# A change to a kernel

A Trainium2 kernel in raw Bass. Each change is traced through the code before it is run; then its result is given, and at the end why.

## The inputs

From the reference program:

~~~python
D_MODEL = 1024
BATCH = 1
SEQ = 512
DEPTH = 1
DEC_BATCH = 8
DEC_SEQ = 1
PAST_LEN = 2048
PAGE_SIZE = 128
N_META = 16
HA = 8
DK_A = 128
DV_A = 128
D_A = HA * DV_A
D_QKV_A = 3 * D_A
CONV_W = 4
CHUNK = 64
HB = 8
DH_B = 128
D_B = HB * DH_B
Q_BLOCK = 128
SB_SCALE = DH_B ** -0.5
D_FF = (((8 * D_MODEL + 2) // 3 + 255) // 256) * 256
D_IN = D_QKV_A + D_A + 2 * HA + 3 * D_B + 2 * D_MODEL
EPS = 1e-6
F32 = jnp.float32
kernel_name = 'hybrid_gdn_stickbreaking_decode_step'
_drawn_inputs = setup_inputs
def setup_inputs(seed: int = 0) -> dict:
    key = jax.random.key(seed)
    ks = jax.random.split(key, 24)
    n_pages = PAST_LEN // PAGE_SIZE
    n_phys = (DEC_BATCH * n_pages * 5 + 3) // 4
    def nrm(k, shape, s):
        return jax.random.normal(k, shape, F32) * s
    page_table = jax.random.permutation(ks[6], n_phys)[:DEC_BATCH * n_pages].reshape(
        DEC_BATCH, n_pages).astype(jnp.int32)
    return {
        'x_prompt': nrm(ks[0], (BATCH, SEQ, D_MODEL), 1.0),
        'x_sample': nrm(ks[1], (DEC_BATCH, DEC_SEQ, D_MODEL), 1.0),
        'cache_k': nrm(ks[2], (DEPTH, n_phys, PAGE_SIZE, HB, DH_B), 1.0),
        'cache_v': nrm(ks[3], (DEPTH, n_phys, PAGE_SIZE, HB, DH_B), 1.0),
        'state_rec': nrm(ks[4], (DEPTH, DEC_BATCH, HA, DK_A, DV_A), 0.1),
        'state_conv': nrm(ks[5], (DEPTH, DEC_BATCH, CONV_W - 1, D_QKV_A), 1.0),
        'page_table': page_table,
        'meta_tokens': nrm(ks[7], (N_META, D_MODEL), 1.0),
        'norm_mix': 1.0 + nrm(ks[8], (DEPTH, D_MODEL), 0.01),
        'w_in': nrm(ks[9], (DEPTH, D_MODEL, D_IN), D_MODEL ** -0.5),
        'conv_w': nrm(ks[10], (DEPTH, CONV_W, D_QKV_A), CONV_W ** -0.5),
        'a_log': jnp.log(jax.random.uniform(ks[11], (DEPTH, HA), F32, 1.0, 16.0)),
        'dt_bias': -4.0 + nrm(ks[12], (DEPTH, HA), 0.5),
        'gdn_norm': 1.0 + nrm(ks[13], (DEPTH, DV_A), 0.01),
        'sb_bias': -6.0 + nrm(ks[21], (DEPTH, HB), 0.5),
        'w_pa': nrm(ks[14], (DEPTH, D_A, D_MODEL), D_A ** -0.5),
        'w_pb': nrm(ks[15], (DEPTH, D_B, D_MODEL), D_B ** -0.5),
        'w_o': nrm(ks[16], (DEPTH, D_MODEL, D_MODEL), D_MODEL ** -0.5),
        'norm_ffn': 1.0 + nrm(ks[17], (DEPTH, D_MODEL), 0.01),
        'w_ffn_in': nrm(ks[18], (DEPTH, D_MODEL, 2 * D_FF), D_MODEL ** -0.5),
        'w_ffn_out': nrm(ks[19], (DEPTH, D_FF, D_MODEL), D_FF ** -0.5),
        'norm_final': 1.0 + nrm(ks[20], (D_MODEL,), 0.01),
    }
def setup_inputs(seed=0):
    import zlib
    import numpy as np
    out = dict(_drawn_inputs(seed))
    spreads = {}
    factors = {'norm_mix': 3.907, 'gdn_norm': 8.0, 'sb_bias': 8.0, 'norm_ffn': 8.0, 'norm_final': 5.915}
    for name, (base, spread) in spreads.items():
        noise = np.random.default_rng([zlib.crc32(name.encode()), seed]).standard_normal(out[name].shape)
        drawn = base * np.exp(spread * noise) if base else spread * noise
        out[name] = __import__('jax').numpy.asarray(drawn.astype(out[name].dtype))
    for name, factor in factors.items():
        out[name] = (out[name] * factor).astype(out[name].dtype)
    return out
~~~

## The kernel

This version passes the check below. Parts that the changes do not touch are left out, as marked.

~~~python
from contextlib import ExitStack
import concourse.bass as bass
from concourse import mybir
F32 = mybir.dt.float32
F32R = mybir.dt.float32r
I32 = mybir.dt.int32
ALU = mybir.AluOpType
ACT = mybir.ActivationFunctionType
AX = mybir.AxisListType
P = 128
D = 1024
KT = D // P
META, SEQ, DB = 16, 512, 8
LP = META + SEQ
TOKENS = LP + DB
HALF = TOKENS // 2
KEPT = TOKENS - META
TT = 5
LAST = TOKENS - 4 * P
LASTP = LP - 4 * P
H = 8
PAGES, PAGE = 16, 128
CW = 4
D_FF = 2816
FT = D_FF // P
SCALE = float(P) ** -0.5
EPS = 1e-6
NQKV = 24
SEGS = 9
RING = 4
CONSTS = 6
# ... lines 32 to 38 stand in the diff
    for name, col in SEG_W:
# ... lines 40 to 47 left out
T_AB, T_Q, T_SEG = 0, 1, 9
T_PB = T_SEG + SEGS * KT
T_O = T_PB + KT
# ... lines 51 to 58 stand in the diff
    return "act"
READ_COUNT = []
for _t in range(TILES):
    READ_COUNT.append(sum(reader(u) == reader(_t) for u in range(_t + 1)))
# ... lines 63 to 66 left out
def piece_of(t):
    return t if t < T_FO else T_FO + 3 * (t - T_FO)
# ... lines 69 to 83 left out
_n = 0
# ... lines 85 to 88 left out
for (_s, _q), _pages in K_PAGES.items():
# ... lines 90 to 92 left out
    elif _s != "att":
        _half, _t = (len(_pages) + 1) // 2, max(KT * 2, KT * _s + 2 * _q - 1)
        K_ISSUE[_t // KT, _t % KT] = K_ISSUE.get((_t // KT, _t % KT), []) + _pages[:_half]
        K_ISSUE[_s, 2 * _q] = K_ISSUE.get((_s, 2 * _q), []) + _pages[_half:]
CONV_ORDER = [*range(H, 2 * H), *range(0, H), *range(2 * H, 3 * H)]
INVERT_AT = {(4, 0): range(0, 9), (4, 1): range(9, 20), (4, 2): range(20, 31)}
# ... lines 99 to 121 stand in the diff
    return sum(quad_ring(m) == quad_ring(n) for m in range(n + 1))
def quad_before(n):
    return max((m for m in range(n) if quad_ring(m) == quad_ring(n)), default=None)
# ... lines 125 to 136 stand in the diff
def fr(v):
    return v.bitcast(F32R)
def build(nc, io):
    with ExitStack() as ctx:
# ... lines 141 to 146 left out
        def sem(name):
            return ctx.enter_context(nc.semaphore(name))
        ps = ctx.enter_context(nc.psum_tensor("ps", [P, 8, 512], F32))
        xn, xn2 = twins("xn", [P, KT, TOKENS])
        obT, obT2 = twins("obT", [P, H, TOKENS])
        wring, wring2 = twins("wring", [P, RING, KT * P])
        kring, kring2 = twins("kring", [P, RING, D])
        vring, vring2 = twins("vring", [P, RING, D])
        qv, qv2 = twins("qv", [P, 4, D])
        qbc, qbc2 = qv[:, 0:2, :], qv2[:, 0:2, :]
        vacc, vacc2 = qv[:, 2:4, :], qv2[:, 2:4, :]
        rows, rows2 = twins("rows", [P, D])
# ... lines 159 to 164 left out
        ident = sb("ident", [P, P])
# ... lines 166 to 169 left out
        lvl, lvl2 = twins("lvl", [P, 7, P])
        selv = sb("selv", [P, H])
        qdram = nc.dram_tensor("qdram", [DB, D], F32).ap()
        cols = sb("cols", [P, 32])
# ... lines 174 to 181 left out
        R, R2 = twins("R", [P, 21056])
        def at(o, *shape):
            n = 1
            for s in shape:
                n *= s
            v = R[:, o:o + n]
            if len(shape) == 2:
                v = v.rearrange("p (a b) -> p a b", a=shape[0])
            return v
        A8 = KT * TOKENS
# ... lines 192 to 209 left out
        cT = at(0, NQKV, TOKENS)
        oaT = at(0, H, TOKENS)
# ... lines 212 to 219 left out
        lsmall = lvl[:, 0:5, :].rearrange("p a n -> p (a n)")
# ... lines 221 to 227 left out
        gm, QL, DC, O, osq = slot(6), slot(7), [in_heads(qbc, 0), slot(2)], in_heads(qbc, 1), slot(3)
        vnb, S = in_heads(vacc, 0), in_heads(vacc, 1)
        Tm = [in_heads(vring, 2), in_heads(vring, 0)]
# ... lines 231 to 237 stand in the diff
        xdram = [nc.dram_tensor(f"xdram{i}", [P, 1024], F32).ap() for i in range(2)]
        a4dram = nc.dram_tensor("a4dram", [H, 256], F32).ap()
# ... lines 240 to 270 stand in the diff
        onr = small[:, 10, :]
        srow = sb("srow", [1, P])
        dsm = sb("dsm", [P, 10, 64])
        krow, vrow = rows[64:P, 0:P], rows[64:P, P:2 * P]
# ... lines 275 to 289 left out
        w_used = sem("w_used")
        act_read = sem("act_read")
        dve_read = sem("dve_read")
# ... lines 293 to 298 left out
        va_c = sem("va_c")
# ... lines 300 to 302 left out
        v_sum, ob_s = sem("v_sum"), sem("ob_s")
        tok_t, tok_a, tok_d = sem("tok_t"), sem("tok_a"), sem("tok_d")
        k_out, v_out, c_out, r_out, y_out = [sem("k_out0"), sem("k_out1")], sem("v_out"), sem("c_out"), sem("r_out"), sem("y_out")
        s_s, s_z, s_abs, s_exp, s_ln, s_sp = (sem(n) for n in ("s_s", "s_z", "s_abs", "s_exp", "s_ln", "s_sp"))
        s_msp, s_c, s_arg, s_marg, s_w, s_av, s_o = (sem(n) for n in ("s_msp", "s_c", "s_arg", "s_marg", "s_w", "s_av", "s_o"))
# ... lines 308 to 321 left out
        g_pe, g_act, g_dve, g_pool = (sem(n) for n in ("g_pe", "g_act", "g_dve", "g_pool"))
        t_in = [sem(f"t_in{i}") for i in range(4)]
# ... lines 324 to 330 stand in the diff
            return 16 * (n // RING + 1)
        pieces = weight_pieces()
        def done(t):
            return piece_of(t) + (3 if t >= T_FO else 1)
        def wait_read(eng, t):
            eng.wait_ge(act_read if reader(t) == "act" else dve_read, READ_COUNT[t])
        def w_load(sp, p):
            name, col, k0, k1, n = pieces[p]
            if p >= RING:
                sp.wait_ge(w_used, p - RING + 1)
            dst = wring[:, p % RING, :].rearrange("p (k n) -> p k n", k=KT)[:, 0:k1 - k0, 0:n]
            src = io[name][k0 * P:k1 * P, col:col + n].rearrange("(k p) n -> p k n", p=P)
            sp.dma_start(dst, src).then_inc(w_in_slot[p % RING], 16)
        def split_hi(act, t):
# ... lines 345 to 366 stand in the diff
            return ps[0:m, 2 * (t % 2):2 * (t % 2) + 2, 0:half_of(t)]
        def kept(v):
            return v[:, META:TOKENS]
        def halves(v):
            return v.rearrange("p (a b) -> p a b", a=2)
        def per_head(v, n):
            return v.unsqueeze(2).to_broadcast([v.shape[0], v.shape[1], n])
# ... lines 374 to 419 left out
        def _(sp):
# ... lines 421 to 447 left out
            def k_page(b, p):
# ... lines 449 to 452 left out
                sp.dma_start(kring[:, n % RING:n % RING + 1, :],
                             io["cache_k"][bass.ds(row, 1), :, :].rearrange("a p n -> p a n"))\
                  .then_inc(k_in[n % RING], 16)
                if p == 6 and b + 1 < DB:
                    spread_q(b + 1)
            def spread_q(b):
                if b >= 2:
                    sp.wait_ge(k_used, PAGES * (b - 1))
                sp.dma_start(qbc[:, b % 2, :], qdram[b:b + 1, :].to_broadcast([P, D])).then_inc(qb_in[b % 2], 16)
            def v_quad(n):
# ... lines 463 to 471 stand in the diff
                    sp.dma_start(ring[:, i:i + 1, :], io["cache_v"][bass.ds(row, 1), :, :].rearrange("a p n -> p a n"))\
# ... lines 473 to 539 left out
            for s in range(SEGS):
                for j in range(KT):
# ... lines 542 to 552 left out
                        decay_dma()
# ... lines 554 to 559 stand in the diff
                    for n in QUAD_ISSUE.get(t, ()):
# ... lines 561 to 572 left out
                if s == 1:
                    for i in range(2 * H):
                        for b, p in K_PAGES["att", i]:
# ... lines 576 to 581 stand in the diff
                    last_inverse()
                    get_inverse(3)
                if s == 4:
# ... lines 585 to 592 stand in the diff
            for t in range(TT):
                sp.wait_ge(tok_a, 2 * TT + t + 1)
                sp.wait_ge(tok_d, 2 * TT + t + 1)
                if t < 4:
                    sp.dma_start(io["y_prompt"][t * P:(t + 1) * P, :], ytok[:, t, :]).then_inc(y_out, 16)
                else:
                    sp.dma_start(io["y_sample"], ytok[0:DB, 4, :]).then_inc(y_out, 16)
# ... lines 600 to 606 left out
        def _(pe):
            mm, tr = nc.tensor.matmul, nc.tensor.transpose
# ... lines 609 to 630 left out
            def tile(t, src, ready=False):
                if t >= 2:
                    wait_read(pe, t - 2)
                m, k, n_k = pieces[piece_of(t)][4], 0, FT if t >= T_FO else KT
                a, n = first_token(t), half_of(t)
                for p in range(piece_of(t), done(t)):
                    pe.wait_ge(w_in_slot[p % RING], slot_value(p))
                    for kk in range(pieces[p][3] - pieces[p][2]):
                        if ready:
                            pe.wait_ge(xn_ready, kk + 1)
                        for i in range(2):
                            last = mm(ps[0:m, 2 * (t % 2) + i, 0:n], w_block(p, kk),
                                      src[:, k, a + i * n:a + i * n + n], start=(k == 0), stop=(k == n_k - 1))
                        k += 1
                    last.then_inc(w_used, 1)
            def tile_split(t, hi, lo, ready=None):
                if t >= 2:
                    wait_read(pe, t - 2)
# ... lines 649 to 663 stand in the diff
                    last.then_inc(w_used, 1)
            def cumulate(b):
# ... lines 666 to 671 left out
                mm(ps[:, 4, 0:P - H], ones[:, :], dsuf[:, 1, H:P], start=False, stop=True).then_inc(d_cum, 1)
# ... lines 673 to 687 left out
            def sum_v(b):
                pe.wait_ge(va_c, b - V_EARLY + 1)
                if b > V_EARLY:
                    pe.wait_ge(ob_s, b - V_EARLY)
# ... lines 692 to 698 stand in the diff
                    pe.wait_ge(tok_a, i - 1)
# ... lines 700 to 964 left out
            def sampled_step(j):
# ... lines 966 to 976 left out
                if j == 2:
                    pe.wait_ge(t_dve, T_VN + 1)
                    tr(ps[0:64, 4, P:2 * P], dsm[:, 3, :], ident[:, :])
                    tr(ps[0:64, 4, 2 * P:3 * P], dsm[:, 1, :], ident[:, :]).then_inc(t_pe, 1)
                    pe.wait_ge(t_dve, T_OSQ)
                    mm(ps[:, 5, 64:128], ones[:, :], dsm[:, 6, :], start=True, stop=True).then_inc(t_pe, 1)
                if j >= 4:
                    j -= 4
                    pe.wait_ge(t_act, 2)
                    pe.wait_ge(t_pool, j + 1)
                    pe.wait_ge(t_dve, T_ROWS)
                    for i in range(4):
# ... lines 989 to 996 stand in the diff
            transpose_x(0, xs0, xs0[:, 4, :])
            pe.wait_ge(par_in, 16 * 8)
            tr(ps[:, 6, 0:25], prow[0:25, :], ident[0:25, 0:25])
            tr(ps[:, 6, P:P + 96], crow[0:96, :], ident[0:96, 0:96]).then_inc(par_t, 1)
# ... lines 1001 to 1009 left out
            wait_read(pe, T_SEG - 1)
            pe.wait_ge(cb_c, 2)
            for h in range(H):
                m = tr(ps[0:DB, 6 + h // 4, (h % 4) * P:(h % 4) * P + P], qbT[:, h, LP:TOKENS], ident[:, :])
            m.then_inc(qr_t, 1)
# ... lines 1015 to 1028 stand in the diff
                        sum_v(SUM_V_AT[s * KT + j])
                    if (s, j) in SUMS_AT:
                        cumulate(SUMS_AT[s, j])
                    if s * KT + j in QUAD_AT:
                        for n in QUAD_AT[s * KT + j]:
# ... lines 1034 to 1066 left out
                if s == 4:
                    wait_read(pe, T_SEG + 5 * KT - 2)
                    wait_read(pe, T_SEG + 5 * KT - 1)
# ... lines 1070 to 1077 stand in the diff
            pe.wait_ge(xt_a, 2 * KT)
# ... lines 1079 to 1084 left out
            pe.wait_ge(a_lo, 2 * KT + FT)
# ... lines 1086 to 1093 left out
        def _(act):
# ... lines 1095 to 1123 left out
            def weights(b):
                act.wait_ge(d_arg, b + 1)
# ... lines 1126 to 1137 stand in the diff
                nc.scalar.copy(dst[0:n, 0:512], ps[0:n, 2 * (i % 2), :]).then_inc(tok_a, 1)
# ... lines 1139 to 1226 left out
            def chunks():
# ... lines 1228 to 1250 left out
                for c in range(TT):
# ... lines 1252 to 1260 left out
                    for g in G2:
                        after("pe", c, "vn", g)
                        nc.scalar.copy(vnb[0:n, 4 * g:4 * g + 4, :], wide(4 + g, c, P)).then_inc(g_act, 1)
                    if c + 1 < TT:
                        decay_columns(c + 1)
                    after("dve", c, "ms")
# ... lines 1267 to 1272 stand in the diff
                           ps[:, 6 + g, 0:4 * n].rearrange("p (h j) -> p h j", h=4), ACT.Copy,
                           scale=cols[:, 24:25]).then_inc(g_act, 1)
# ... lines 1275 to 1279 left out
            def sampled_out():
                act.wait_ge(t_dve, T_ON)
# ... lines 1282 to 1295 left out
            for s in range(SEGS):
                for j in range(KT):
# ... lines 1298 to 1306 left out
                    elif s in (2, 3, 4):
# ... lines 1308 to 1345 left out
                            q_square(2 * n - 33)
                        if n == 22:
                            q_rows()
# ... lines 1349 to 1358 stand in the diff
                        sampled_out()
                    if s * KT + j in SUM_V_AT:
                        put_o(SUM_V_AT[s * KT + j])
                    if s * KT + j in LAST_QUAD:
                        put_v(LAST_QUAD[s * KT + j])
# ... lines 1364 to 1369 left out
                if s == 4:
# ... lines 1371 to 1378 stand in the diff
            copy_x(1, hT)
            def h_there(base):
                def wait(k):
                    act.wait_ge(dve_read, base + k + 1)
# ... lines 1383 to 1407 left out
        def _(dve):
# ... lines 1409 to 1414 left out
            def normalise(u, src, w0, rs):
                dve.wait_ge(sq_used, KT * (u + 1))
                a = META if u else 0
                rs = rs[:, a:TOKENS]
# ... lines 1419 to 1421 left out
                v.reciprocal(rs, rs).then_inc(rc_ready, 1)
# ... lines 1423 to 1429 stand in the diff
                if u == 1:
                    act_lo(dve, 2 * KT - 1, x_hi[KT - 1], x_full[KT - 1], x_lo[KT - 1])
            def k_page(b, p):
                n = b * PAGES + p
                dve.wait_ge(k_in[n % RING], slot_value(n))
# ... lines 1435 to 1450 left out
            def chain_sp(b):
                dve.wait_ge(d_ln, b + 1)
                if b >= 1:
                    dve.wait_ge(d_cum, b)
                v.scalar_tensor_tensor(dsp[:, :], dz[:, b % 4, :], 0.0, de[:, :], ALU.max, ALU.add)\
                    .then_inc(d_sp, 1)
                dve.wait_ge(d_sp, b + 1)
                src = dsp[:, :]
                for i, step in enumerate((H, 2 * H, 4 * H, 8 * H)):
                    dst = dsuf[:, i % 2, :]
                    v.tensor_copy(dst[:, P - step:P], src[:, P - step:P])
                    v.tensor_tensor(dst[:, 0:P - step], src[:, 0:P - step], src[:, step:P], ALU.add).then_inc(d_suf, 1)
                    dve.wait_ge(d_suf, 4 * b + i + 1)
                    src = dst
            def chain_arg(b):
                dve.wait_ge(d_cum, b + 1)
                v.tensor_tensor(dz[:, b % 4, :], dz[:, b % 4, :], ps[:, 4, 0:P], ALU.subtract).then_inc(d_arg, 1)
# ... lines 1468 to 1600 left out
            def chunks():
# ... lines 1602 to 1653 left out
                for c in range(TT):
# ... lines 1655 to 1699 left out
                    v.tensor_tensor(O[0:n, :, :], O[0:n, :, :], per_head(onr[0:n, 2 * H:3 * H], P), ALU.mult)\
# ... lines 1701 to 1706 stand in the diff
                    ins.then_inc(t_dve, 1)
                    count[0] += 1
                    dve.wait_ge(t_dve, count[0])
                def bh(x):
                    return x.rearrange("p (b h) -> p b h", h=H)
# ... lines 1712 to 1719 stand in the diff
                step(v.tensor_tensor(bh(t1), of(2), bh(t1), ALU.subtract))
                step(v.tensor_tensor(vn, t1, be, ALU.mult))
                step(v.tensor_tensor(t2, sqk[:, :, 0], eg, ALU.mult))
# ... lines 1723 to 1735 stand in the diff
                            r = 16 * j + 4 * i + r4
                            m = v.scalar_tensor_tensor(st[:, r, :], st[:, r, :], eg[:, r:r + 1],
                                                       ps[:, 4 + i % 2, r4 * P:r4 * P + P], ALU.mult, ALU.add)
                        m.then_inc(t_dve, 1)
# ... lines 1740 to 1756 left out
            v.memset(R[:, 2 * A8:2 * A8 + P], 0.0).then_inc(kpad, 1)
            dve.wait_ge(qr_t, 1)
# ... lines 1759 to 1765 stand in the diff
# ... lines 1766 to 1769 left out
                for q in range(4):
# ... lines 1771 to 1777 left out
# ... lines 1778 to 1792 stand in the diff
# ... lines 1793 to 1806 left out
                if s == 4:
# ... lines 1808 to 1810 left out
                    for i in range(6):
                        dve.wait_ge(co_t, i + 1)
# ... lines 1813 to 1825 stand in the diff
                    split_lo(dve, T_O)
            act_lo(dve, KT - 1, m_hi[KT - 1], m_full[KT - 1], m_lo[KT - 1])
            split_lo(dve, T_O + 1)
# ... lines 1829 to 1838 left out
            for n in range(FT + 1):
                if n < FT:
                    split_lo(dve, T_FI + 2 * n + 2)
                    if n < FT - 1:
                        split_lo(dve, T_FI + 2 * n + 3)
                if n >= 1:
                    act_lo(dve, 2 * KT + n - 1, h_hi[n - 1], h_full[n - 1], h_lo[n - 1])
# ... lines 1846 to 1852 stand in the diff
                dve.wait_ge(w_used, done(T_FO + n))
                v.tensor_tensor(halves(kept(hT[:, n, :])), halves(kept(hT[:, n, :])), pair(T_FO + n), ALU.add)\
                    .then_inc(dve_read, 1)
                if n + 2 < KT:
                    split_lo(dve, T_FO + n + 2)
            dve.wait_ge(dve_read, READ_COUNT[T_FO + KT - 1])
# ... lines 1859 to 1862 left out
        def _(pool):
            g_ = nc.gpsimd
# ... lines 1865 to 1986 left out
            for c in range(TT):
# ... lines 1988 to 2000 left out
                g_.tensor_tensor(osq[0:n, :, :], O[0:n, :, :], O[0:n, :, :], ALU.mult).then_inc(g_pool, 1)
# ... lines 2002 to 2004 left out
            def masked_rows(j):
# ... lines 2006 to 2023 stand in the diff
AB_X, AB_G, AB_B, AB_END, AB_DEND = 4, 6, 5, 10, 6
N_ROWS, N_END = 3, 13
T_VN, T_OSQ, T_ROWS, T_ON, T_S0 = 5, 9, 11, 13, 13
# ... lines 2027 to 2039 left out
def kernel(**inputs):
# ... lines 2041 to 2045 left out
    for name, shape in _VIEWS.items():
        a = _np.ascontiguousarray(inputs[name]).reshape(shape)
        arrays[f"in_{name}"] = a
        io[name] = nc.dram_tensor(f"in_{name}", shape, mybir.dt.from_np(a.dtype), kind="ExternalInput").ap()
    io["state_conv3"] = io["state_conv"].rearrange("(b i) n -> b i n", i=3)
    for name, shape, _ in _OUTS:
        io[name] = nc.dram_tensor(f"out_{name}", shape, F32, kind="ExternalOutput").ap()
# ... lines 2053 to 2055 left out
~~~

## The check

Each version is built for the chip and then run in the instruction-level simulator with its race detector on. The run must end, and the outputs must be finite and agree with the reference within bounds. A version can fail by a data race, a semaphore race, a deadlock, NaN or inf, wrong values, a read of memory that it has not written, or a refusal by the build. The simulator fills memory that was never written with NaN and refuses most reads of bytes that still belong to an earlier tile.

## Change 1, to the kernel above

~~~diff
--- before.py
+++ after.py
@@ -32,7 +32,7 @@
 NEG = -1.0e30
 C_QKV, C_Z, C_AB, C_Q, C_K, C_V, C_GA, C_GB = 0, 3072, 4096, 4112, 5136, 6160, 7184, 8208
 SEG_W = [("w_in", C_K), ("w_in", C_V), ("w_in", C_QKV + D), ("w_in", C_QKV), ("w_in", C_QKV + 2 * D),
-         ("w_in", C_Z), ("w_in", C_GA), ("w_pa", 0), ("w_in", C_GB)]
+         ("w_in", C_Z), ("w_in", C_GA), ("w_in", C_GB), ("w_pa", 0)]
 def weight_pieces():
     out = [("w_in", C_AB, 0, KT, 2 * H)]
     out += [("w_in", C_Q + P * n, 0, KT, P) for n in range(KT)]
@@ -51,8 +51,9 @@
 T_FI = T_O + KT
 T_FO = T_FI + 2 * FT
 TILES = T_FO + KT
+FIRST_SPLIT = T_SEG + 5 * KT
 def reader(t):
-    if T_SEG + 7 * KT <= t < T_SEG + 8 * KT or T_PB <= t < T_FI or t >= T_FO:
+    if T_SEG + 8 * KT <= t < T_FI or t >= T_FO:
         return "dve"
     if T_FI <= t < T_FO:
         return "act" if (t - T_FI) % 2 == 0 else "dve"
@@ -99,23 +100,23 @@
 KN_SS = {**{h: h + 1 for h in range(H)}, H: H + 1}
 def conv_at(u):
     return T_SEG + 2 * KT + u
-SOFT_AT = {(0, 5): 0, (1, 4): 1, (2, 0): 2, (2, 3): 3, (2, 7): 4, (6, 0): 5, (6, 4): 6, (8, 0): 7}
-SUMS_AT = {(0, 6): 0, (1, 5): 1, (2, 0): 2, (2, 5): 3, (3, 1): 4, (6, 0): 5, (6, 5): 6, (8, 0): 7}
-WEIGHT_AT = {(1, 1): 0, (1, 7): 1, (2, 1): 2, (2, 7): 3, (3, 3): 4, (6, 1): 5, (6, 6): 6, (8, 1): 7}
-SP_AT = {(0, 3): 0, (1, 2): 1, (2, 0): 2, (2, 2): 3, (3, 0): 4, (6, 0): 5, (6, 2): 6, (8, 0): 7}
-ARG_AT = {(1, 0): 0, (1, 3): 1, (2, 0): 2, (2, 3): 3, (3, 1): 4, (6, 0): 5, (6, 2): 6, (8, 0): 7}
+SOFT_AT = {(0, 5): 0, (1, 4): 1, (2, 0): 2, (2, 3): 3, (2, 7): 4, (6, 0): 5, (6, 4): 6, (7, 2): 7}
+SUMS_AT = {(0, 6): 0, (1, 5): 1, (2, 0): 2, (2, 5): 3, (3, 1): 4, (6, 0): 5, (6, 4): 6, (7, 2): 7}
+WEIGHT_AT = {(1, 1): 0, (1, 7): 1, (2, 1): 2, (2, 7): 3, (3, 3): 4, (6, 2): 5, (6, 6): 6, (7, 4): 7}
+SP_AT = {(0, 3): 0, (1, 2): 1, (2, 0): 2, (2, 2): 3, (3, 0): 4}
+SP_TILE = {(6, 0): 5, (6, 4): 6, (7, 2): 7}
+ARG_AT = {(1, 0): 0, (1, 3): 1, (2, 0): 2, (2, 3): 3, (3, 1): 4}
+ARG_TILE = {(6, 1): 5, (6, 5): 6, (7, 3): 7}
 QUADS = 4
 V_EARLY = 0
-QUAD_TILES = [8 * 5 + 2, 8 * 5 + 4, 8 * 5 + 6]
-QUAD_TILES += sorted([*range(8 * 6, 8 * 8 + 7), *range(8 * 6 + 2, 8 * 8 + 7, 4)])
+QUAD_TILES = [41, 42, 43, 44, 44, 45, 45, 46, 46, 47] + [i for i in range(8 * 6, 8 * 8 + 7) if i != 8 * 7 + 3]
 QUAD_AT = {}
 for _n, _t in enumerate(QUAD_TILES):
     QUAD_AT.setdefault(_t, []).append(_n)
 N_HALF = 2 * V_EARLY * QUADS
 N_QUAD = (DB - V_EARLY) * QUADS
-FIRST_LATE = 3
 def quad_ring(n):
-    return 1 if n < FIRST_LATE else (n - FIRST_LATE) % 2
+    return n % 2
 def quad_of(n):
     return V_EARLY + n // QUADS, n % QUADS
 def quad_use(n):
@@ -125,12 +126,7 @@
 QUAD_ISSUE = {}
 for _n in range(N_QUAD):
     _m = quad_before(_n)
-    if _n == 0:
-        _t = 8 * 5
-    elif _n == FIRST_LATE:
-        _t = 8 * 6
-    else:
-        _t = QUAD_TILES[_m] + 1
+    _t = 8 * 5 if _m is None else QUAD_TILES[_m] + 1
     QUAD_ISSUE.setdefault(max(_t, max(QUAD_ISSUE, default=0)), []).append(_n)
 LAST_QUAD = {QUAD_TILES[n]: quad_of(n)[0] for n in range(QUADS - 1, N_QUAD, QUADS)}
 SUM_V_AT = {t + 1: b for t, b in LAST_QUAD.items()}
@@ -231,7 +227,7 @@
         Um = [in_heads(vring, 3), in_heads(vring, 1)]
         U4 = lsmall[:, 0:P].rearrange("p (h j) -> p h j", h=H)
         vflat = vring[:, 2:4, :].rearrange("p a n -> p (a n)")
-        ztmp = vflat[:, 0:2 * TOKENS].rearrange("p (a t) -> p a t", a=2)
+        ztmp = vacc[:, 1, :].rearrange("p (a t) -> p a t", a=2)
         vhalf = qv[:, 2:4, :].rearrange("p a n -> p (a n)")[:, SB_ALL:SB_ALL + 512]
         qsq = [vacc[:, :, :].rearrange("p a n -> p (a n)")[:, LP * i:LP * i + LP] for i in range(3)]
         adram = nc.dram_tensor("adram", [P, 1024], F32).ap()
@@ -240,31 +236,41 @@
         x4dram = nc.dram_tensor("x4dram", [H, 256], F32).ap()
         cvt = vacc[:, 1, 64:64 + NQKV * DB].rearrange("p (n b) -> p n b", b=DB)
         st = at(G0, 64, P)
-        ksel = vring[64:P, 0:2, :].rearrange("p a (r j) -> p (a r) j", r=8)
-        sgA = at(A8, KT, TOKENS)
-        sgB = at(2 * A8, KT, TOKENS)
-        mT = at(3 * A8, KT, TOKENS)
-        hT = at(0, KT, TOKENS)
-        xs1, xs1_end = at(A8, TT - 1, D), at(4 * A8 + 2 * TOKENS, D)
-        hid = at(A8, FT, TOKENS)
-        gtmp = at(A8 + FT * TOKENS, 2, TOKENS)
+        def masked_keys(a):
+            return cT[64:P, 2 * H + a, 0:512].rearrange("p (r j) -> p r j", r=4)
+        obdram = nc.dram_tensor("obdram", [P, H, 512], F32).ap()
+        obR = at(A8, H, TOKENS)
+        sgA = at(2 * A8, KT, TOKENS)
+        sgB = at(3 * A8, KT, TOKENS)
+        mT = sgA
+        hT = at(A8, KT, TOKENS)
+        xs1, xs1_end = at(0, TT - 1, D), at(4 * A8 + 2 * TOKENS, D)
+        gtmp = at(0, 2, TOKENS)
         sq1 = at(3 * A8 + TT * D, 2, TOKENS)
         rstd1 = at(3 * A8 + TT * D + 2 * TOKENS, TOKENS)
-        ytok = at(A8, TT, D)
-        whi, wlo = vring2, wring2
+        ytok = at(2 * A8, TT, D)
+        def w_high(p, n):
+            return qbc2[:, p % 2, 0:n] if p < T_O else vring2[:, p % RING, 0:n]
+        wlo = wring2
         def flat(buf):
             return buf[:, :, :].rearrange("p a n -> p (a n)")
         def cut(buf, n, o=0):
             return [buf[:, o + i * TOKENS:o + (i + 1) * TOKENS] for i in range(n)]
         def low_parts(ob, r, k, q, va, lv, ro):
-            return (cut(r, KT, 3 * A8), cut(flat(ob), KT),
-                    cut(flat(k), 7) + cut(r, 7, A8 + (FT + 2) * TOKENS) + cut(flat(q), 3) + cut(flat(va), 3)
-                    + cut(flat(lv), 1) + cut(ro, 1))
-        m_full, x_full, h_full = low_parts(obT, R, kring, qbc, vacc, lvl, rows)
-        m_lo, x_lo, h_lo = low_parts(obT2, R2, kring2, qbc2, vacc2, lvl2, rows2)
-        m_hi = cut(flat(kring2), 7) + cut(flat(qbc2), 1)
-        x_hi = cut(flat(xn2), KT)
-        h_hi = cut(R2, FT, A8)
+            return (cut(r, KT, 2 * A8), cut(flat(ob), KT),
+                    cut(flat(k), 7) + cut(r, 6, 2 * TOKENS) + cut(r, 1, 2 * A8 + FT * TOKENS) + cut(flat(q), 3)
+                    + cut(flat(va), 3) + cut(flat(lv), 1) + cut(ro, 1))
+        def kept_all(views):
+            return [v[:, META:TOKENS] for v in views]
+        m_full, x_full, h_full = (kept_all(v) for v in low_parts(obT, R, kring, qbc, vacc, lvl, rows))
+        m_lo, x_lo, h_lo = (kept_all(v) for v in low_parts(obT2, R2, kring2, qbc2, vacc2, lvl2, rows2))
+        m_hi = kept_all(cut(flat(kring2), 7) + cut(flat(qbc2), 1))
+        x_hi = kept_all(cut(flat(xn2), KT))
+        h_hi = kept_all(cut(R2, FT, 2 * A8))
+        n_full, n_hi, n_lo = (kept_all(cut(flat(b), KT)) for b in (xn, obT2, xn2))
+        oa_full, oa_lo = kept_all(cut(R, KT)), kept_all(cut(R2, KT))
+        oa_hi = [R2[:, 4 * A8 + KEPT * i:4 * A8 + KEPT * i + KEPT] for i in range(7)] + [flat(lvl2)[:, 0:KEPT]]
+        ob_full, ob_hi, ob_lo = kept_all(cut(R, KT, A8)), kept_all(cut(flat(obT2), KT)), kept_all(cut(R2, KT, A8))
         sq2, rstd2 = obT[:, 0:2, :], obT[:, 2, :]
         small = sb("small", [P, 11, 40])
         gt, bt, gP, eG, eR, eL, nbG, tmp1, tmp2, eal = (small[:, i, :] for i in range(10))
@@ -324,7 +330,8 @@
         t_pe, t_dve, t_act, t_pool = (sem(n) for n in ("t_pe", "t_dve", "t_act", "t_pool"))
         z_done, zs_done = sem("z_done"), sem("zs_done")
         zs_cp = sem("zs_cp")
-        zsv = vflat[:, 2 * D - H * DB:2 * D].rearrange("p (h b) -> p h b", h=H)
+        zsv = lsmall[:, 560:560 + H * DB].rearrange("p (h b) -> p h b", h=H)
+        g_hi, g_lo, ob_out, ob_in = sem("g_hi"), sem("g_lo"), sem("ob_out"), sem("ob_in")
         w_hi, w_lo = sem("w_hi"), sem("w_lo")
         a_full, a_hi, a_lo = sem("a_full"), sem("a_hi"), sem("a_lo")
         def slot_value(n):
@@ -345,22 +352,31 @@
             for p in range(piece_of(t), done(t)):
                 n = (pieces[p][3] - pieces[p][2]) * P
                 act.wait_ge(w_in_slot[p % RING], slot_value(p))
-                nc.scalar.activation(fr(whi[:, p % RING, 0:n]), wring[:, p % RING, 0:n], ACT.Copy).then_inc(w_hi, 1)
+                if FIRST_SPLIT + 2 <= p < T_O:
+                    act.wait_ge(w_used, p - 1)
+                nc.scalar.activation(fr(w_high(p, n)), wring[:, p % RING, 0:n], ACT.Copy).then_inc(w_hi, 1)
         def split_lo(dve, t):
             for p in range(piece_of(t), done(t)):
                 n = (pieces[p][3] - pieces[p][2]) * P
-                dve.wait_ge(w_hi, p - piece_of(T_O) + 1)
-                nc.vector.tensor_tensor(fr(wlo[:, p % RING, 0:n]), wring[:, p % RING, 0:n], whi[:, p % RING, 0:n],
+                dve.wait_ge(w_hi, p - FIRST_SPLIT + 1)
+                nc.vector.tensor_tensor(fr(wlo[:, p % RING, 0:n]), wring[:, p % RING, 0:n], w_high(p, n),
                                         ALU.subtract).then_inc(w_lo, 1)
         def act_hi(act, i, dst, src):
             if i < 2 * KT:
                 act.wait_ge(a_full, i + 1)
             else:
                 act.wait_ge(dve_read, READ_COUNT[T_FI + 2 * (i - 2 * KT) + 1])
-            nc.scalar.activation(fr(kept(dst)), kept(src), ACT.Copy).then_inc(a_hi, 1)
+            nc.scalar.activation(fr(dst), src, ACT.Copy).then_inc(a_hi, 1)
         def act_lo(dve, i, hi, full, lo):
             dve.wait_ge(a_hi, i + 1)
-            nc.vector.tensor_tensor(fr(kept(lo)), kept(full), kept(hi), ALU.subtract).then_inc(a_lo, 1)
+            nc.vector.tensor_tensor(fr(lo), full, hi, ALU.subtract).then_inc(a_lo, 1)
+        def gate_hi(dst, src):
+            nc.scalar.activation(fr(dst), src, ACT.Copy).then_inc(g_hi, 1)
+        def gate_lo(dve, i, hi, full, lo):
+            dve.wait_ge(g_hi, i + 1)
+            nc.vector.tensor_tensor(fr(lo), full, hi, ALU.subtract).then_inc(g_lo, 1)
+        def sampled_columns(views):
+            return [v[:, KEPT - DB:KEPT] for v in views]
         def w_block(p, k):
             return wring[:, p % RING, :].rearrange("p (k n) -> p k n", k=KT)[:, k, 0:pieces[p][4]]
         def pair(t, m=P):
@@ -463,9 +479,6 @@
                 b, g = quad_of(n)
                 if quad_before(n) is not None:
                     sp.wait_ge(v_used, quad_before(n) + 1)
-                if n == FIRST_LATE:
-                    sp.wait_ge(zs_done, 1)
-                    sp.wait_ge(t_dve, T_S0 + 16)
                 ring = (vring, kring)[quad_ring(n)]
                 for i in range(4):
                     row = page_row(b, 4 * g + i)
@@ -554,6 +567,7 @@
                     if s == 6 and j == 0:
                         for i in range(4):
                             store_states(i)
+                        sp.dma_start(obR[:, :, META:LP], obdram[:, :, :]).then_inc(ob_in, 16)
                     if s < 2:
                         for b, p in K_ISSUE[s, j]:
                             k_page(b, p)
@@ -576,6 +590,9 @@
                             k_page(b, p)
                         if i == 0:
                             store_kv()
+                if s == 1:
+                    sp.wait_ge(s_o, H)
+                    sp.dma_start(obdram[:, :, :], obT[:, :, META:LP]).then_inc(ob_out, 16)
                 if s == 4:
                     get_inverse(1)
                     get_inverse(2)
@@ -585,8 +602,7 @@
                     gdn_dma()
             for p in range(T_SEG + SEGS * KT + 3, T_O):
                 w_load(sp, p)
-            sp.wait_ge(r_out, 16 * 5)
-            wait_read(sp, T_SEG + 8 * KT - 1)
+            sp.wait_ge(w_used, done(T_SEG + 9 * KT - 1))
             load_x_again()
             for p in range(T_O, len(pieces)):
                 w_load(sp, p)
@@ -649,15 +665,14 @@
                 k, n_k = 0, FT if t >= T_FO else KT
                 n = half_of(t)
                 for p in range(piece_of(t), done(t)):
-                    pe.wait_ge(w_lo, p - piece_of(T_O) + 1)
+                    pe.wait_ge(w_lo, p - FIRST_SPLIT + 1)
                     for kk in range(pieces[p][3] - pieces[p][2]):
-                        w_h, w_l = (b[:, p % RING, kk * P:kk * P + P] for b in (whi, wlo))
+                        w_h, w_l = w_high(p, KT * P)[:, kk * P:kk * P + P], wlo[:, p % RING, kk * P:kk * P + P]
                         if ready is not None:
                             pe.wait_ge(a_lo, ready + k + 1)
                         for w, x in ((w_h, hi), (w_h, lo), (w_l, hi)):
                             for i in range(2):
-                                last = mm(ps[:, 2 * (t % 2) + i, 0:n], fr(w),
-                                          fr(x[k][:, META + i * n:META + i * n + n]),
+                                last = mm(ps[:, 2 * (t % 2) + i, 0:n], fr(w), fr(x[k][:, i * n:i * n + n]),
                                           start=(k == 0 and w is w_h and x is hi),
                                           stop=(k == n_k - 1 and w is w_l))
                         k += 1
@@ -692,7 +707,7 @@
                 else:
                     pe.wait_ge(selv_ready, 4)
                 for h in range(H):
-                    m = mm(ps[:, 5, h:h + 1], vacc[:, b % 2, h * P:h * P + P], selv[:, h:h + 1], start=True, stop=True)
+                    m = mm(ps[:, 5, h:h + 1], vacc[:, 0, h * P:h * P + P], selv[:, h:h + 1], start=True, stop=True)
                 m.then_inc(v_sum, 1)
             def to_tokens(i, src, t):
                 if i >= 2:
@@ -989,8 +1004,7 @@
                         if 4 * j + i >= 2:
                             pe.wait_ge(t_dve, T_S0 + 4 * j + i - 1)
                         for r4 in range(4):
-                            r = 4 * i + r4
-                            m = mm(ps[:, 4 + i % 2, r4 * P:r4 * P + P], ksel[:, r, :], vrow[:, :],
+                            m = mm(ps[:, 4 + i % 2, r4 * P:r4 * P + P], masked_keys(i)[:, r4, :], vrow[:, :],
                                    start=True, stop=True)
                         m.then_inc(t_pe, 1)
             pe.wait_ge(const_ready, CONSTS)
@@ -1015,14 +1029,19 @@
             pe.wait_ge(qr_c, 1)
             decay_rows()
             for s in range(SEGS):
-                src = oaT if s == 7 else xn
-                if s == 7:
-                    pe.wait_ge(z_done, KT)
-                    pe.wait_ge(zs_done, 1)
+                if s == 5:
+                    pe.wait_ge(g_lo, KT)
+                if s == 8:
+                    pe.wait_ge(g_lo, 2 * KT)
                 if s == 6:
                     pe.wait_ge(t_dve, T_S0 + 16)
                 for j in range(KT):
-                    tile(T_SEG + s * KT + j, src)
+                    if s < 5:
+                        tile(T_SEG + s * KT + j, xn)
+                    elif s < 8:
+                        tile_split(T_SEG + s * KT + j, n_hi, n_lo)
+                    else:
+                        tile_split(T_SEG + s * KT + j, oa_hi, oa_lo)
                     if s == 5:
                         sampled_step(j)
                     if s * KT + j in SUM_V_AT:
@@ -1070,8 +1089,9 @@
                     chunks()
                     conv_rows()
             pe.wait_ge(ob_s, DB - V_EARLY)
+            pe.wait_ge(g_lo, 3 * KT + 1)
             for n in range(KT):
-                tile(T_PB + n, obT)
+                tile_split(T_PB + n, ob_hi, ob_lo)
             wait_read(pe, T_PB + 6)
             wait_read(pe, T_PB + 7)
             transpose_x(1, xs1, xs1_end)
@@ -1126,12 +1146,12 @@
                 go(dw[:, b, :], dz[:, b % 4, :], ACT.Exp).then_inc(d_w, 1)
             def put_v(b):
                 act.wait_ge(v_used, QUADS * (b - V_EARLY + 1))
-                if b >= V_EARLY + 2:
-                    act.wait_ge(v_sum, b - V_EARLY - 1)
-                nc.scalar.copy(vacc[:, b % 2, :].rearrange("p (a n) -> p a n", a=2), ps[:, 6:8, :]).then_inc(va_c, 1)
+                if b > V_EARLY:
+                    act.wait_ge(v_sum, b - V_EARLY)
+                nc.scalar.copy(vacc[:, 0, :].rearrange("p (a n) -> p a n", a=2), ps[:, 6:8, :]).then_inc(va_c, 1)
             def put_o(b):
                 act.wait_ge(v_sum, b - V_EARLY + 1)
-                nc.scalar.copy(obT[:, :, LP + b], ps[:, 5, 0:H]).then_inc(ob_s, 1)
+                nc.scalar.copy(obR[:, :, LP + b], ps[:, 5, 0:H]).then_inc(ob_s, 1)
             def token_bank(i, dst, t):
                 act.wait_ge(tok_t, i + 1)
                 n = kept_rows(t) if i >= 2 * TT else rows_of(t)
@@ -1267,6 +1287,11 @@
                     go(onr[0:n, H:2 * H], onr[0:n, 0:H], ACT.Sqrt, bias=epsc[0:n, :]).then_inc(g_act, 1)
                     if c + 1 < TT:
                         levels(c + 1)
+                    if 1 <= c <= 3:
+                        if c == 1:
+                            act.wait_ge(ob_out, 16)
+                        for k in range(3 * c - 3, min(3 * c, KT)):
+                            gate_hi(n_hi[k], n_full[k])
                     for g in G2:
                         after("pe", c, "ot", g)
                         go(oaT[:, 4 * g:4 * g + 4, t0:t0 + n],
@@ -1349,10 +1374,27 @@
                     elif s == 5:
                         if j >= 2:
                             act.wait_ge(z_done, j - 1)
+                        split_hi(act, t + 1)
                         act.wait_ge(w_used, done(t))
-                        go(halves(kept(ztmp[:, j % 2, :])), pair(t), ACT.Silu).then_inc(act_read, 1)
-                    elif s in (6, 8):
+                        b = 2 * (t % 2)
+                        go(ztmp[:, j % 2, 0:260], ps[:, b, 0:260], ACT.Silu)
+                        go(ztmp[:, j % 2, 260:512], ps[:, b + 1, 0:252], ACT.Silu)
+                        go(zsv[:, j, :], ps[:, b + 1, 252:260], ACT.Silu).then_inc(act_read, 1)
+                    elif s in (6, 7):
+                        split_hi(act, t + 1)
                         read_tile(t, (sgA if s == 6 else sgB)[:, j, :], ACT.Sigmoid)
+                        if s == 6:
+                            if j == 0:
+                                act.wait_ge(zs_done, 1)
+                                act.wait_ge(z_done, KT)
+                                act.wait_ge(r_out, 16 * 5)
+                            gate_hi(oa_hi[j], oa_full[j])
+                    elif s == 8:
+                        split_hi(act, t + 1)
+                        if j == 0:
+                            act.wait_ge(w_used, done(T_SEG + 8 * KT - 1))
+                            act.wait_ge(ob_in, 16)
+                        gate_hi(ob_hi[j][:, 0:512], ob_full[j][:, 0:512])
                     if s == 5 and j == 3:
                         sampled_root()
                     if s == 5 and j == 5:
@@ -1371,8 +1413,13 @@
                     silu_conv(NQKV - 2)
                     silu_conv(NQKV - 1)
                     chunks()
+                    split_hi(act, FIRST_SPLIT)
             act.wait_ge(v_used, N_QUAD)
+            act.wait_ge(ob_s, DB - V_EARLY)
+            nc.scalar.activation(fr(obT2[:, :, LP:TOKENS]), obR[:, :, LP:TOKENS], ACT.Copy).then_inc(g_hi, 1)
             for n in range(KT):
+                if n + 1 < KT:
+                    split_hi(act, T_PB + n + 1)
                 act_hi(act, n, m_hi[n], m_full[n])
                 if n in (5, 6):
                     split_hi(act, T_O + n - 5)
@@ -1423,7 +1470,7 @@
                 dve.wait_ge(rc_ready, u + 1)
                 for k in range(KT):
                     dst, full = (x_full[k], a_full) if u == 1 else (xn[:, k, :], xn_ready)
-                    v.scalar_tensor_tensor(dst[:, a:TOKENS], src[:, k, a:TOKENS], cols[:, w0 + k:w0 + k + 1], rs,
+                    v.scalar_tensor_tensor(dst if u == 1 else dst[:, a:TOKENS], src[:, k, a:TOKENS], cols[:, w0 + k:w0 + k + 1], rs,
                                            ALU.mult, ALU.mult).then_inc(full, 1)
                     if u == 1 and k >= 1:
                         act_lo(dve, KT + k - 1, x_hi[k - 1], x_full[k - 1], x_lo[k - 1])
@@ -1701,6 +1748,11 @@
                         .then_inc(g_dve, 1)
                     if c + 1 < TT:
                         levels(c + 1)
+                    if 1 <= c <= 3:
+                        if c == 1:
+                            dve.wait_ge(w_used, done(T_SEG + 5 * KT - 1))
+                        for k in range(3 * c - 3, min(3 * c, KT)):
+                            gate_lo(dve, k, n_hi[k], n_full[k], n_lo[k])
             def sampled_delta():
                 count = [0]
                 def step(ins):
@@ -1712,8 +1764,12 @@
                 def of(i):
                     return cT[:, H * i:H * i + H, LP:TOKENS].rearrange("p h b -> p b h")
                 qk, kk, t1, vn, t2, o, osq, rs, eg, be = (dsm[:, i, :] for i in range(10))
+                z = FIRST_SPLIT
+                split_lo(dve, z)
                 step(v.tensor_tensor(bh(qk), of(0), of(1), ALU.mult))
                 step(v.tensor_copy(bh(kk), of(1)))
+                split_lo(dve, z + 1)
+                split_lo(dve, z + 2)
                 dve.wait_ge(t_pe, 2)
                 sqk = ps[:, 4, 0:P].rearrange("p (r two) -> p r two", two=2)
                 step(v.tensor_tensor(t1, sqk[:, :, 1], eg, ALU.mult))
@@ -1723,13 +1779,16 @@
                 step(v.tensor_tensor(o, vn, ps[:, 5, 0:64], ALU.mult))
                 step(v.tensor_tensor(o, o, t2, ALU.add))
                 step(v.tensor_tensor(osq, o, o, ALU.mult))
+                split_lo(dve, z + 3)
                 dve.wait_ge(t_pe, 3)
                 step(v.tensor_copy(vrow[:, :], ps[0:64, 4, P:2 * P]))
                 step(v.tensor_copy(krow[:, :], ps[0:64, 4, 2 * P:3 * P]))
+                split_lo(dve, z + 4)
                 dve.wait_ge(t_act, 2)
                 step(v.reciprocal(rs, rs))
                 step(v.tensor_tensor(o, o, rs, ALU.mult))
                 for j in range(4):
+                    split_lo(dve, z + 5 + j)
                     for i in range(4):
                         dve.wait_ge(t_pe, 5 + 4 * j + i)
                         for r4 in range(4):
@@ -1759,7 +1818,7 @@
             v.tensor_copy(qrow[:, :].rearrange("p (a n) -> p a n", a=2), ps[0:DB, 6:8, :]).then_inc(qr_c, 1)
             decays()
             log_decays()
-            for s in range(SEGS):
+            for s in range(5):
                 if s == 1:
                     dve.wait_ge(ab_a, 8)
                     v.scalar_tensor_tensor(nbG, bt, -1.0, eG, ALU.mult, ALU.mult).then_inc(n_bg, 1)
@@ -1778,15 +1837,6 @@
                     if s in (2, 3, 4) and (s - 2) * KT + 2 * q >= 2:
                         conv((s - 2) * KT + 2 * q - 2)
                         conv((s - 2) * KT + 2 * q - 1)
-                    if s == 7:
-                        for j in (2 * q, 2 * q + 1):
-                            dve.wait_ge(act_read, READ_COUNT[T_SEG + 6 * KT + j])
-                            dve.wait_ge(w_used, done(T_SEG + s * KT + j))
-                            v.tensor_tensor(halves(kept(mT[:, j, :])), halves(kept(sgA[:, j, :])), pair(T_SEG + s * KT + j), ALU.mult)\
-                                .then_inc(dve_read, 1)
-                        continue
-                    if s == 5:
-                        continue
                     for b, p in K_PAGES.get((s, q), []):
                         k_page(b, p)
                     if (s, q) == (3, 3):
@@ -1813,13 +1863,34 @@
                         v.tensor_copy(convrow_sb[0:11, i, :], ps[0:11, (0, 1, 2, 3, 6, 7)[i], :])\
                             .then_inc(co_c, 1)
                     sampled_delta()
+            for s in (6, 7, 8):
+                for j in range(KT):
+                    t = T_SEG + s * KT + j
+                    split_lo(dve, t + 1)
+                    if (s, j) in SP_TILE:
+                        chain_sp(SP_TILE[s, j])
+                    if (s, j) in ARG_TILE:
+                        chain_arg(ARG_TILE[s, j])
+                    if s == 6:
+                        gate_lo(dve, KT + j, oa_hi[j], oa_full[j], oa_lo[j])
+                    if s == 8:
+                        gate_lo(dve, 2 * KT + j, ob_hi[j][:, 0:512], ob_full[j][:, 0:512], ob_lo[j][:, 0:512])
+                        dve.wait_ge(act_read, READ_COUNT[T_SEG + 6 * KT + j])
+                        dve.wait_ge(w_used, done(t))
+                        v.tensor_tensor(halves(kept(sgA[:, j, :])), halves(kept(sgA[:, j, :])), pair(t), ALU.mult)\
+                            .then_inc(dve_read, 1)
+            dve.wait_ge(g_hi, 3 * KT + 1)
+            nc.vector.tensor_tensor(fr(R2[:, A8:2 * A8].rearrange("p (h t) -> p h t", h=H)[:, :, LP:TOKENS]), obR[:, :, LP:TOKENS], obT2[:, :, LP:TOKENS], ALU.subtract)\
+                .then_inc(g_lo, 1)
             for n in range(KT):
-                dve.wait_ge(act_read, READ_COUNT[T_SEG + 8 * KT + n])
+                if n + 1 < KT:
+                    split_lo(dve, T_PB + n + 1)
+                dve.wait_ge(act_read, READ_COUNT[T_SEG + 7 * KT + n])
                 dve.wait_ge(w_used, done(T_PB + n))
                 v.tensor_tensor(halves(kept(sgB[:, n, :])), halves(kept(sgB[:, n, :])), pair(T_PB + n), ALU.mult)\
                     .then_inc(dve_read, 1)
                 dve.wait_ge(dve_read, READ_COUNT[T_PB + n])
-                v.tensor_tensor(kept(mT[:, n, :]), kept(mT[:, n, :]), kept(sgB[:, n, :]), ALU.add).then_inc(a_full, 1)
+                v.tensor_tensor(m_full[n], m_full[n], kept(sgB[:, n, :]), ALU.add).then_inc(a_full, 1)
                 if n >= 1:
                     act_lo(dve, n - 1, m_hi[n - 1], m_full[n - 1], m_lo[n - 1])
                 if n == KT - 1:
@@ -1846,7 +1917,7 @@
                 if n < FT:
                     dve.wait_ge(act_read, READ_COUNT[T_FI + 2 * n])
                     dve.wait_ge(w_used, done(T_FI + 2 * n + 1))
-                    v.tensor_tensor(halves(kept(h_full[n])), halves(kept(gtmp[:, n % 2, :])), pair(T_FI + 2 * n + 1), ALU.mult)\
+                    v.tensor_tensor(halves(h_full[n]), halves(kept(gtmp[:, n % 2, :])), pair(T_FI + 2 * n + 1), ALU.mult)\
                         .then_inc(dve_read, 1)
             split_lo(dve, T_FO + 1)
             for n in range(KT):
@@ -2006,18 +2077,19 @@
                 pool.wait_ge(t_dve, T_ROWS)
                 if j:
                     pool.wait_ge(t_pe, 4 + 4 * j)
-                g_.tensor_tensor(ksel[:, :, :], krow[:, :].unsqueeze(1).to_broadcast([64, 16, P]),
-                                 per_head(ident[64:P, 64 + 16 * j:64 + 16 * j + 16], P), ALU.mult).then_inc(t_pool, 1)
+                for a in range(4):
+                    o = 64 + 16 * j + 4 * a
+                    m = g_.tensor_tensor(masked_keys(a), krow[:, :].unsqueeze(1).to_broadcast([64, 4, P]),
+                                         per_head(ident[64:P, o:o + 4], P), ALU.mult)
+                m.then_inc(t_pool, 1)
             for j in range(KT):
                 pool.wait_ge(act_read, READ_COUNT[T_SEG + 5 * KT + j])
-                g_.tensor_copy(zsv[:, j, :], ztmp[:, j % 2, LP:TOKENS]).then_inc(zs_cp, 1)
-                g_.tensor_tensor(oaT[:, j, META:LP], oaT[:, j, META:LP], ztmp[:, j % 2, META:LP], ALU.mult).then_inc(z_done, 1)
+                g_.tensor_tensor(oaT[:, j, META:LP], oaT[:, j, META:LP], ztmp[:, j % 2, :], ALU.mult).then_inc(z_done, 1)
                 if 3 <= j < 7:
                     pool.wait_ge(z_done, j + 1)
                     masked_rows(j - 3)
                     pool.wait_ge(t_pool, j - 2)
             pool.wait_ge(t_act, 3)
-            pool.wait_ge(zs_cp, KT)
             g_.tensor_tensor(oaT[:, :, LP:TOKENS], oaT[:, :, LP:TOKENS], zsv[:, :, :], ALU.mult).then_inc(zs_done, 1)
 NPHYS = 160
 NCONST = 12
~~~

### Trace

1. The hunks, in diff order.
 - `SEG_W` swaps the last two segments, so s=7 is the GB gate and s=8 is `w_pa`. `FIRST_SPLIT` is added and `reader` shifts.
 - The SOFT/SUMS/WEIGHT tables move, and `SP_TILE` and `ARG_TILE` are added.
 - `QUAD_TILES` starts denser, `quad_ring` is n%2, `FIRST_LATE` goes.
 - `ztmp` moves to `vacc[:,1]`; `ksel` becomes `masked_keys` in cT; `obR`, `obdram`, new sg/m/h/hid places and `kept_all` views appear.
 - `zsv` moves to `lsmall`; semaphores `g_hi`, `g_lo`, `ob_out`, `ob_in` are added.
 - The split helpers use `w_high` (qbc before T_O) and count from FIRST_SPLIT.
 - SP drops the FIRST_LATE waits and adds the obdram store and load; `load_x_again` has a new wait.
 - PE: split matmuls for s≥5 and T_PB, `sum_v` reads `vacc[:,0]`, masked keys are the stationary operand.
 - ACT: `put_v`, `put_o`, gate splits. DVE: split_lo calls, and loops for s=6,7,8. Pool: masked rows and z products.

2. Schedule arithmetic. `QUAD_TILES = [41, 42, 43, 44, 44, 45, 45, 46, 46, 47] + ...`. The appended range is 48..70 without 59, 22 entries, total 32 = N_QUAD (8*4). Count agrees. `LAST_QUAD` takes n=3 → tile 44 (b=0), n=7 → tile 46 (b=1), n=11 → QUAD_TILES[11]=49 (b=2). `SUM_V_AT` is therefore {45:0, 47:1, 50:2, ...}. In the old list, n=3 fell on tile 48, so the first sum was at 49, in s=6. Now two sums fall inside s=5, at j=5 and j=7.

3. Quad issue. n=0 and 1 have no predecessor and go at tile 40; n=2 at QUAD_TILES[0]+1=42; n=3 at 43; n=4 at 44. Quad 3 is consumed at 44, so its pages are issued in time. No hang shows here.

4. Weight splits in s=5. PE tile 45 (p=54) waits `w_lo` ≥ 6. DVE does `split_lo(z+5)` before its j=0 state updates, which needs `w_hi` ≥ 6 from ACT at iteration j=4. ACT's `act.wait_ge(w_used, p - 1)` for p=54 is 53, met by tile 52. For p=57, issued at j=7, the wait is 56, met by tile 55. DVE's j=3 split needs that ninth `w_hi`, and PE's `sampled_step(7)` i=2 needs DVE step 12 behind it; ACT reaches the split before waiting for tile 56. The chain moves.

5. Which PSUM banks are live in s=5, j=4..7? `sampled_step(j)` writes `ps[:, 4 + i % 2, r4 * P:r4 * P + P]`. For j=5 (inner 1), step 7 (i=3) writes all of bank 5. It waits t_dve ≥ T_S0+6, so DVE has finished step 5, the previous user of bank 5. DVE reads step 7 after `dve.wait_ge(t_pe, 5 + 4 * j + i)` = 12, from `ps[:, 4 + i % 2, ...]`, also bank 5.

6. What comes next on PE in the same iteration? `if s == 5: sampled_step(j)` is followed by `if s * KT + j in SUM_V_AT`, and 5*8+5=45 is in it. `sum_v(0)` waits `va_c` ≥ 1, then, b being V_EARLY, `selv_ready` ≥ 4. It then writes `ps[:, 5, h:h + 1]` for h=0..7, columns 0..7 of bank 5, start=True. Those columns belong to step 7's r4=0 product.

7. Does either wait stand for DVE having read step 7? `va_c` comes from `put_v(0)`, which ACT does at tile 44, behind `v_used` ≥ 4 and PE work of tile 44. That precedes even the issue of step 7, so it cannot follow DVE's read. `selv_ready` guards the selector; its increments are in left-out lines, and nothing printed ties it to a late state step. `sampled_step` itself ends at `m.then_inc(t_pe, 1)`. The wait that protected the old placement, `if s == 6: pe.wait_ge(t_dve, T_S0 + 16)`, is still there, but it comes three iterations later.

8. So PE runs straight from step 7's matmuls to `sum_v(0)`. DVE can only begin its read on that t_pe increment, so the PE write and the VectorE read of bank 5 are unordered. The Trainium skill's PSUM page says two engines on the same bank and quadrant at once raise a collision, even at disjoint columns. Here the columns overlap as well.

9. Does it recur? At tile 47, `sum_v(1)` follows step 15 (bank 5). It waits `va_c` ≥ 2 and `ob_s` ≥ 1, both ACT events; neither follows DVE's step 15. Another pair: ACT's `put_o(0)` reads `ps[:, 5, 0:H]` at tile 45, while PE's `sampled_step(6)` step 9 rewrites bank 5 after waiting only for t_dve T_S0+8. Tile 46's waits are `act_read` for tile 44 and `w_lo` for p=55, whose ACT half precedes `put_o` in ACT's order. Nothing makes PE wait for that copy either.

10. `put_o(0)` into `obR[:, :, LP + b]`: obR is cT heads 8..15, whose sampled columns `of(1)` DVE reads. Those reads are the first two steps, and `sampled_out` waits `t_dve` ≥ T_ON = 13 before this `put_o` on ACT. That closes it.

11. `masked_keys`: cT heads 16..19, columns 0:512, partitions 64:128. `of(2)` reads columns 528 onward, so they are disjoint. sgA lands there in s=6, whose PE entry follows T_S0+16, and ACT reads a tile only after `w_used`. Closed.

12. `ztmp` is 1024 floats as 2×512; ACT writes 260+252 = 512 and 8 go to `zsv`. The widths agree. Whether the final prompt state in `vacc[:,1]` has been stored by then depends on left-out lines. `masked_rows` has Pool work with SBUF operands only, legal.

13. DVE order for s=6: `chain_sp(5)` at (6,0) and `chain_arg(5)` at (6,1) match SUMS (6,0) and WEIGHT (6,2). No cycle appears in the printed lines.

14. Weighing. No deadlock shows up to tile 45, and the bank 5 conflict holds on any schedule because PE has no wait between step 7 and `sum_v(0)`. Overwritten columns could also give wrong state values, but the unordered access is met first. The forecast is a data race in PSUM bank 5, between PE's `sum_v(0)` and DVE's read of the sampled state update.

Verdict before the run: it fails with a data race (chance of passing: 5 in 100).

### Result

The version failed with a data race.

~~~text
RaceCondition: Single-core race (core 0)
WRITE(qv) without proper synchronization with prior op READ(qv) that updates r_out to 16, but this WRITE only waited on r_out >= 0. The prior op is SDMA packets on HWDGE queue of SP (qSPDynamicHW) engines 0,1,2,3,4,5,6,7,8,9,10,11,12,13,14,15 (#277 on engine 0).
Prior Instruction I-2215 :  SP DMACopy wait:S[g_dve]>=100 out=[dt.float32@out_rec_prompt_set:[[128, 128], [16384, 8], [1, 128]]] in=[dt.float32@qv_set+3072:[[4096, 128], [128, 8], [1, 128]]] queue=qSPDynamicHW mode=Copy oob_is_err=True cce_op=AluOpType.bypass single_packet=False ant_dge_precooked=True  update:S[r_out]+=16
Current Instruction I-13833 : ACT Activation wait:S[w_used]>=50 out=[dt.float32@qv_set+3072:[[4096, 128], [1, 260]]] in=[dt.float32@ps_set+1024:[[4096, 128], [1, 260]], 0, 1, 0] func=ActivationFunctionType.Silu 
~~~

## Why change 1 failed

Another version passed the same check. Against the failing version:

~~~diff
--- before.py
+++ after.py
@@ -1042,10 +1042,14 @@
                         tile_split(T_SEG + s * KT + j, n_hi, n_lo)
                     else:
                         tile_split(T_SEG + s * KT + j, oa_hi, oa_lo)
+                    if s * KT + j in SUM_V_AT:
+                        if s == 5:
+                            pe.wait_ge(t_dve, T_S0 + 4 * (j - 4))
+                        sum_v(SUM_V_AT[s * KT + j])
+                        if s == 5:
+                            pe.wait_ge(ob_s, SUM_V_AT[s * KT + j] - V_EARLY + 1)
                     if s == 5:
                         sampled_step(j)
-                    if s * KT + j in SUM_V_AT:
-                        sum_v(SUM_V_AT[s * KT + j])
                     if (s, j) in SUMS_AT:
                         cumulate(SUMS_AT[s, j])
                     if s * KT + j in QUAD_AT:
@@ -1372,9 +1376,13 @@
                         if n == 22:
                             q_rows()
                     elif s == 5:
+                        if j == 0:
+                            act.wait_ge(r_out, 16)
                         if j >= 2:
                             act.wait_ge(z_done, j - 1)
                         split_hi(act, t + 1)
+                        if t - T_SEG in SUM_V_AT:
+                            put_o(SUM_V_AT[t - T_SEG])
                         act.wait_ge(w_used, done(t))
                         b = 2 * (t % 2)
                         go(ztmp[:, j % 2, 0:260], ps[:, b, 0:260], ACT.Silu)
@@ -1399,7 +1407,7 @@
                         sampled_root()
                     if s == 5 and j == 5:
                         sampled_out()
-                    if s * KT + j in SUM_V_AT:
+                    if s != 5 and s * KT + j in SUM_V_AT:
                         put_o(SUM_V_AT[s * KT + j])
                     if s * KT + j in LAST_QUAD:
                         put_v(LAST_QUAD[s * KT + j])
@@ -1421,8 +1429,8 @@
                 if n + 1 < KT:
                     split_hi(act, T_PB + n + 1)
                 act_hi(act, n, m_hi[n], m_full[n])
-                if n in (5, 6):
-                    split_hi(act, T_O + n - 5)
+                if n >= 6:
+                    split_hi(act, T_O + n - 6)
             copy_x(1, hT)
             def h_there(base):
                 def wait(k):
~~~

The decisive change is the new home of `ztmp`. `ztmp = vacc[:, 1, :]` is `qv` slot 3, starting at element 3072. The same slot holds `S = in_heads(vacc, 1)`, the prompt's final recurrent state. SP's I-2215 reads it from `qv_set+3072` into `out_rec_prompt` after `g_dve` reaches 100, and adds 16 to `r_out` on completion.

At s=5, j=0 ACT runs `go(ztmp[:, j % 2, 0:260], ...)`, I-13833, behind `w_used` >= 50. That shows PE finished piece 49, not that the store has finished reading. The version's `act.wait_ge(r_out, 16 * 5)` comes only at s=6. Before the change `ztmp` lay in `vflat`, part of `vring`, so this write did not touch `S`.

The repair's `act.wait_ge(r_out, 16)` at s=5, j=0 cures it. Sixteen is enough because the message shows this store brings `r_out` to 16, and `store_states` is issued only at s=6. Later `ztmp` writes follow on the same engine.

The rule comes from the message and from the DMA skill page: only the full completion count tells that a DMA is finished. A chip has the same unordered overwrite and could store gate values as state. How often is not run.

The trace in hindsight. The outcome was reached by a wrong cause: step 14 chose `sum_v(0)` in PSUM bank 5, while the message names `qv`. Step 12 touched the real pair but stopped at "depends on left-out lines". The store is indeed left out, yet the printed ACT branch has no `r_out` wait before s=6.

Step 14, "the unordered access is met first", is false: the reported write is at tile 40, `sum_v(0)` at tile 45.

Step 7, "precedes even the issue of step 7", holds: step 7 waits for DVE's step 5, which comes after `split_lo(z + 6)`, and ACT makes that piece's high half only after `put_v(0)`.

By the printed waits the bank 5 race of steps 8 and 9 stands in the failing version; the message does not settle it. The passing version lacks it, through the `t_dve` and `ob_s` waits around an earlier `sum_v`.

To carry over. When a scratch view moves onto a buffer that an output DMA still reads, look for a wait that shows that DMA complete, such as one on its completion semaphore, before the scratch's first write, on the writing engine or ahead of a signal that the writing engine waits for; a wait placed one segment later does not cover it.
